# A change to a kernel

A Trainium2 kernel in Tile. Each change is traced through the code before it is run; then its result is given, and at the end why.

## The inputs

From the reference program:

~~~python
D_MODEL = 2048
BATCH = 1
SEQ = 256
DEPTH = 1
CHUNK = 64
N_HEADS_M = 4
HEAD_DIM_M = 256
D_M = N_HEADS_M * HEAD_DIM_M
N_HEADS_SB = 8
HEAD_DIM_SB = 128
D_SB = N_HEADS_SB * HEAD_DIM_SB
CONV_W = 4
D_FF = 5632
D_PLE = 256
Q_BLOCK = 128
ALPHA = (2.0 * DEPTH) ** 0.25
BETA = (8.0 * DEPTH) ** -0.25
LN_EPS = 1e-5
NEG_BIG = -1e30
F_BIAS_LO = 3.0
F_BIAS_HI = 6.0
IN_COLS = 4 * D_M + 2 * N_HEADS_M + 3 * D_SB + 2 * D_MODEL
kernel_name = "hybrid_mlstm_stickbreaking_macaron_deepnorm"
_drawn_inputs = setup_inputs
def setup_inputs(seed: int = 0) -> dict:
    key = jax.random.key(seed)
    ks = jax.random.split(key, 24)
    f32 = jnp.float32
    def nrm(k, shape, scale):
        return jax.random.normal(k, shape, f32) * scale
    col_scale = jnp.concatenate([
        jnp.ones((2 * D_M,), f32), jnp.full((D_M,), BETA, f32),
        jnp.ones((D_M + 2 * N_HEADS_M + 2 * D_SB,), f32), jnp.full((D_SB,), BETA, f32),
        jnp.ones((2 * D_MODEL,), f32)])
    f_bias = jnp.linspace(F_BIAS_LO, F_BIAS_HI, N_HEADS_M, dtype=f32)
    b_gates_m = jnp.concatenate([nrm(ks[5], (DEPTH, N_HEADS_M), 0.1),
                                 f_bias[None, :] + nrm(ks[6], (DEPTH, N_HEADS_M), 0.1)], axis=-1)
    return {
        "x": nrm(ks[0], (BATCH, SEQ, D_MODEL), 1.0),
        "p": nrm(ks[1], (DEPTH, BATCH, SEQ, D_PLE), 1.0),
        "ffn1_w1": nrm(ks[2], (DEPTH, D_MODEL, D_FF), D_MODEL ** -0.5),
        "ffn1_w3": nrm(ks[3], (DEPTH, D_MODEL, D_FF), D_MODEL ** -0.5),
        "ffn1_w2": nrm(ks[4], (DEPTH, D_FF, D_MODEL), BETA * D_FF ** -0.5),
        "ln1_g": 1.0 + nrm(ks[7], (DEPTH, D_MODEL), 0.02),
        "ln1_b": nrm(ks[8], (DEPTH, D_MODEL), 0.02),
        "w_in": nrm(ks[9], (DEPTH, D_MODEL, IN_COLS), D_MODEL ** -0.5) * col_scale,
        "b_gates_m": b_gates_m,
        "conv_m": nrm(ks[10], (DEPTH, CONV_W, 2 * D_M), CONV_W ** -0.5),
        "norm_m": 1.0 + nrm(ks[11], (DEPTH, D_M), 0.02),
        "w_up_m": nrm(ks[12], (DEPTH, D_M, D_MODEL), BETA * D_M ** -0.5),
        "w_up_sb": nrm(ks[13], (DEPTH, D_SB, D_MODEL), BETA * D_SB ** -0.5),
        "w_out": nrm(ks[14], (DEPTH, D_MODEL, D_MODEL), BETA * D_MODEL ** -0.5),
        "ln2_g": 1.0 + nrm(ks[15], (DEPTH, D_MODEL), 0.02),
        "ln2_b": nrm(ks[16], (DEPTH, D_MODEL), 0.02),
        "ffn2_w1": nrm(ks[17], (DEPTH, D_MODEL, D_FF), D_MODEL ** -0.5),
        "ffn2_w3": nrm(ks[18], (DEPTH, D_MODEL, D_FF), D_MODEL ** -0.5),
        "ffn2_w2": nrm(ks[19], (DEPTH, D_FF, D_MODEL), BETA * D_FF ** -0.5),
        "ln3_g": 1.0 + nrm(ks[20], (DEPTH, D_MODEL), 0.02),
        "ln3_b": nrm(ks[21], (DEPTH, D_MODEL), 0.02),
        "w_ple_gate": nrm(ks[22], (DEPTH, D_MODEL, D_MODEL), D_MODEL ** -0.5),
        "w_ple_proj": nrm(ks[23], (DEPTH, D_PLE, D_MODEL), D_PLE ** -0.5),
    }
def setup_inputs(seed=0):
    import zlib
    import numpy as np
    out = dict(_drawn_inputs(seed))
    spreads = {}
    factors = {'ln1_g': 3.088,
     'ln1_b': 2.885,
     'norm_m': 8.0,
     'ln2_g': 3.022,
     'ln2_b': 3.196,
     'ln3_g': 3.201,
     'ln3_b': 3.073}
    for name, (base, spread) in spreads.items():
        noise = np.random.default_rng([zlib.crc32(name.encode()), seed]).standard_normal(out[name].shape)
        drawn = base * np.exp(spread * noise) if base else spread * noise
        out[name] = jnp.asarray(drawn.astype(out[name].dtype))
    for name, factor in factors.items():
        out[name] = (out[name] * factor).astype(out[name].dtype)
    return out
~~~

## The kernel

This version passes the check below. Parts that the changes do not touch are left out, as marked.

~~~python
import heapq
from contextlib import ExitStack
import concourse.bass as bass
import concourse.tile as tile
from concourse import mybir
from concourse._compat import with_exitstack
F32 = mybir.dt.float32
F32R = mybir.dt.float32r
ACT = mybir.ActivationFunctionType
ALU = mybir.AluOpType
P = 128
S = 256
TT = S // P
D = 2048
FF = 5632
HM, DM = 4, 256
HS, DS = 8, 128
PLE = 256
ALPHA = 2.0 ** 0.25
EPS = 1e-5
COL = 512
RAW_BUFS = 8
SPLIT_BUFS = 6
TEMP_BUFS = 8
BIG_BUFS = 22
PSUM_BUFS = 8
SKEW = 6
WARM = 5
WARM2 = 2
EXTRA = (-6, -3, -2)
ON_POOL = (-6, -2, 3, 8)
DELAY = {
    "form": 2.0, "ln_turn": 5.0, "ln_step": 1.7, "h": 3.0, "mt": 3.2,
    "sbt": 4.6, "g0": 3.0, "g1": 4.0, "g2": 12.0, "cv0": 1.0, "cv1": 3.5, "cv2": 1.3,
    "m0": 3.0, "m1": 0.6, "m2": 0.6, "m3": 4.6, "m4": 4.6, "s0": 6.6, "s1": 6.7, "s2": 5.0,
}
class Sched:
    def __init__(self):
        self.now = 0.0
        self.heap = []
        self.count = 0
    def spawn(self, gen, delay=0.0):
        self.count += 1
        heapq.heappush(self.heap, (self.now + delay, self.count, gen))
    def step(self):
        due, _, gen = heapq.heappop(self.heap)
        try:
            delay = next(gen)
        except StopIteration:
            return
        self.count += 1
        heapq.heappush(self.heap, (max(due, self.now) + delay, self.count, gen))
    def run(self):
        while self.heap and self.heap[0][0] <= self.now + 1e-9:
            self.step()
    def until(self, ready):
        while not ready():
            assert self.heap, "nothing left to run"
            self.step()
class ActT:
    def __init__(self, alloc, forms=None):
        self.alloc = alloc
        self.forms = forms
        self.tiles = {}
        self.left = {}
    def get(self, c, tt):
        if (c, tt) not in self.tiles:
            self.tiles[c, tt] = self.alloc()
            self.left[c, tt] = 4
        return self.tiles[c, tt]
    def mark(self, c, tt, n):
        self.left[c, tt] -= n
    def ready(self, c, tt):
        return self.left.get((c, tt)) == 0
class Raw:
    def __init__(self, src, cols):
        self.src, self.cols, self.tile = src, cols, None
class Weight:
    def __init__(self, raw, loads, frees, make=None):
        self.raw, self.loads, self.frees, self.make = raw, loads, frees, make
        self.cols, self.uses, self.index, self.made = raw.cols, 0, None, False
class Unit:
    def __init__(self, tile, tt, acc, act, chunk, sub, start, stop, done):
        self.tile, self.cols, self.tt, self.acc = tile, tile.cols, tt, acc
        self.act, self.chunk, self.sub = act, chunk, sub
        self.start, self.stop, self.done = start, stop, done
        tile.uses += 1
class Boundary:
    pass
def weave(main, side):
    n = sum(isinstance(u, Unit) for u in main)
    out, at, seen = [], 0, 0
    for u in main:
        out.append(u)
        if isinstance(u, Unit):
            seen += 1
            while at < len(side) and at * n < seen * len(side):
                out.append(side[at])
                at += 1
    return out
def flat(pairs):
    return [u for p in pairs for u in p]
def skewed(pairs):
    return [p[0] for p in pairs] + [p[1] for p in pairs]
@with_exitstack
def kernel_body(
    ctx: ExitStack,
    tc: tile.TileContext,
    x, p, ffn1_w1, ffn1_w3, ffn1_w2, ln1_g, ln1_b, w_in, b_gates_m, conv_m, norm_m,
    w_up_m, w_up_sb, w_out, ln2_g, ln2_b, ffn2_w1, ffn2_w3, ffn2_w2, ln3_g, ln3_b,
    w_ple_gate, w_ple_proj, out,
):
    nc = tc.nc
    x, out = x[0], out[0]
    p = p[0, 0]
    w_in, w_out, w_up_m, w_up_sb = w_in[0], w_out[0], w_up_m[0], w_up_sb[0]
    consts = ctx.enter_context(tc.tile_pool(name="consts", bufs=1))
    res_pool = ctx.enter_context(tc.tile_pool(name="res", bufs=1))
    raw_pool = ctx.enter_context(tc.tile_pool(name="raw", bufs=RAW_BUFS))
    split_pool = ctx.enter_context(tc.tile_pool(name="split", bufs=SPLIT_BUFS))
    big_pool = ctx.enter_context(tc.tile_pool(name="big", bufs=BIG_BUFS))
    temp_pool = ctx.enter_context(tc.tile_pool(name="temp", bufs=TEMP_BUFS))
    small = ctx.enter_context(tc.tile_pool(name="small", bufs=4))
    ps_pool = ctx.enter_context(tc.tile_pool(name="ps", bufs=PSUM_BUFS, space=bass.MemoryType.PSUM))
    ctx.enter_context(tc.manual_schedule())
    sched = Sched()
    temps = [0]
    def temp():
        sched.until(lambda: temps[0] < TEMP_BUFS)
        temps[0] += 1
        return temp_pool.tile([P, COL], F32, name="temp", tag="temp")
    def drop(n=1):
        temps[0] -= n
    def misc(shape):
        return ps_pool.tile(shape, F32, name="ms", tag="ps")
    def big(shape=(P, 1024)):
        return big_pool.tile(list(shape), F32, name="big", tag="big")
    def act_tile():
        return big_pool.tile([P, 2, 4, P], F32R, name="actT", tag="big")
    tables = {ACT.Silu: "silu_and_others", ACT.Sigmoid: "sigmoid_and_others", ACT.Sqrt: "sqrt_and_others",
              ACT.Exp: "natural_log_exp_and_others", ACT.Ln: "natural_log_exp_and_others"}
    table = [None]
    def use_table(func):
        if func in tables and tables[func] != table[0]:
            table[0] = tables[func]
            nc.scalar.preload_act_table_set(table[0])
    def activate(out, in_, func, **kw):
        use_table(func)
        nc.scalar.activation(out, in_, func, **kw)
    ones = consts.tile([P, P], F32, name="ones")
    nc.vector.memset(ones[:], 1.0)
    ident = consts.tile([P, P], F32, name="ident")
    nc.gpsimd.affine_select(ident[:], ones[:], pattern=[[-1, P]], compare_op=ALU.is_equal,
                            fill=0.0, base=0, channel_multiplier=1)
    eps = consts.tile([P, 1], F32, name="eps")
    nc.vector.memset(eps[:], EPS)
    xres = [res_pool.tile([P, D], F32, name=f"xres{t}") for t in range(TT)]
    def load_x(c, t):
        cs = slice(c * COL, (c + 1) * COL)
        nc.sync.dma_start(out=xres[t][:, cs], in_=x[t * P:(t + 1) * P, cs])
    tri = consts.tile([P, P], F32, name="tri")
    nc.gpsimd.affine_select(tri[:], ones[:], pattern=[[-1, P]], compare_op=ALU.is_ge,
                            fill=0.0, base=0, channel_multiplier=1)
    sel = consts.tile([HM, HM, P], F32, name="sel")
    nc.vector.memset(sel[:], 1.0)
    nc.gpsimd.affine_select(sel[:], sel[:], pattern=[[-1, HM], [0, P]], compare_op=ALU.is_equal,
                            fill=0.0, base=0, channel_multiplier=1)
    def split_psum(hi, lo, ps):
        nc.scalar.copy(hi, ps)
        nc.vector.tensor_tensor(out=lo, in0=ps, in1=hi, op=ALU.subtract)
    def transposed(src, act, c, t):
        ps = misc([P, 4, P])
        for k in range(4):
            nc.tensor.transpose(ps[:, k], src[:, k * P:(k + 1) * P], ident[:])
        dst = act.get(c, t)
        split_psum(dst[:, 0], dst[:, 1], ps[:])
        act.mark(c, t, 4)
        if act.forms and all(act.ready(c, h) for h in range(TT)):
            sched.spawn(form_turn(act, c), DELAY["form"])
    def form_turn(act, c):
        a = [temp() for _ in range(TT)]
        for t in range(TT):
            src = act.tiles[c, t]
            nc.vector.tensor_tensor(out=a[t].rearrange("q (k s) -> q k s", s=P), in0=src[:, 0], in1=src[:, 1],
                                    op=ALU.add)
        s12, s34 = temp(), temp()
        l, r = slice(0, 2 * P), slice(2 * P, 4 * P)
        for dst, in0, in1, op in ((s12[:, l], a[1][:, l], a[1][:, r], ALU.add),
                                  (s12[:, r], s12[:, l], a[0][:, l], ALU.subtract),
                                  (s34[:, l], a[0][:, l], a[1][:, l], ALU.subtract),
                                  (s34[:, r], a[0][:, r], s12[:, r], ALU.subtract)):
            nc.vector.tensor_tensor(out=dst, in0=in0, in1=in1, op=op)
        drop(2)
        yield 0.0
        for h, src in enumerate((s12, s34)):
            dst = act.forms.get(c, h)
            split_psum(dst[:, 0], dst[:, 1], src.rearrange("q (k s) -> q k s", s=P))
            drop()
            act.forms.mark(c, h, 4)
    def rows_of(w, r, col0, cols):
        return Raw(w[r:r + 2 * P, col0:col0 + cols].rearrange("(k p) c -> p k c", p=P), cols)
    def plain(raw):
        return Weight(raw, [raw], [raw])
    def group(w, row0, rows, col0, cols, act, done, act0=0):
        n = rows // (2 * P)
        accs = [{} for _ in range(TT)]
        pairs = []
        for i in range(n):
            tile = plain(rows_of(w, row0 + 2 * P * i, col0, cols))
            pairs.append([Unit(tile, t, accs[t], act, act0 + i // 2, 2 * (i % 2),
                               i == 0, i == n - 1, done) for t in range(TT)])
        return pairs
    def seven(wa, wb, rows, col0, cols, act, done):
        n = rows // (4 * P)
        accs = {m: {} for m in range(1, 8)}
        def unit(m, i, tile, src, half, sub):
            return Unit(tile, half, accs[m], src, i, sub, i == 0, i == n - 1, lambda ps, t, m=m: done(m, ps))
        def minus(out, a, b):
            def make():
                nc.vector.tensor_tensor(out=out.tile[:, :, :cols], in0=a.tile[:, :, :cols], in1=b.tile[:, :, :cols],
                                        op=ALU.subtract)
            return make
        units = []
        for m, sub in ((1, 0), (2, 2)):
            for i in range(n):
                units.append(unit(m, i, plain(rows_of(wa, (4 * i + sub) * P, col0, cols)), act, 0, sub))
        for i in range(n):
            b11, b12, b22, b21 = (rows_of(w, (4 * i + sub) * P, col0, cols)
                                  for w, sub in ((wa, 0), (wb, 0), (wb, 2), (wa, 2)))
            units += [
                unit(5, i, Weight(b11, [b11, b12], [], minus(b11, b12, b11)), act.forms, 0, 0),
                unit(7, i, Weight(b12, [b22], [b12], minus(b12, b22, b12)), act.forms, 1, 0),
                unit(6, i, Weight(b11, [], [], minus(b11, b22, b11)), act.forms, 0, 2),
                unit(4, i, Weight(b21, [b21], [b11, b21], minus(b21, b11, b21)), act, 1, 2),
                unit(3, i, Weight(b22, [], [b22]), act.forms, 1, 2),
            ]
        return units
    program = []
    def boundary():
        program.append(Boundary())
    class Norm:
        def __init__(self, g, b, act, after):
            self.g_in, self.b_in, self.act, self.after = g, b, act, after
            self.stats, self.half = {}, {}
        def load(self):
            use_table(ACT.Sqrt)
            self.g, self.b = [big(), big()], [big(), big()]
            for k in range(2):
                ks = slice(k * 1024, (k + 1) * 1024)
                nc.sync.dma_start(out=self.g[k][:], in_=self.g_in[ks].partition_broadcast(P))
                nc.sync.dma_start(out=self.b[k][:], in_=self.b_in[ks].partition_broadcast(P))
        def chunk(self, t, c):
            if t not in self.stats:
                self.stats[t] = small.tile([P, 4, 6], F32, name="stats", tag="stats")
            nc.vector.bn_stats(out=self.stats[t][:, c], in_=xres[t][:, c * COL:(c + 1) * COL])
            if c == 3:
                sched.spawn(self.finish(t))
        def finish(self, t):
            mv = small.tile([P, 2], F32, name="mv", tag="mv")
            nc.vector.bn_aggr(out=mv[:], in_=self.stats[t][:])
            rstd = small.tile([P, 1], F32, name="rstd", tag="rstd")
            activate(rstd[:], mv[:, 1:2], ACT.Sqrt, bias=eps[:, 0:1])
            nc.vector.reciprocal(out=rstd[:], in_=rstd[:])
            for c in range(4):
# ... lines 265 to 268 left out
                nc.vector.tensor_tensor(out=xs, in0=xs, in1=self.g[c // 2][:, gs], op=ALU.mult)
                nc.gpsimd.tensor_tensor(out=xs, in0=xs, in1=self.b[c // 2][:, gs], op=ALU.add)
                sched.spawn(self.turn(t, c), DELAY["ln_turn"])
                yield DELAY["ln_step"]
        def turn(self, t, c):
            xs = xres[t][:, c * COL:(c + 1) * COL]
            transposed(xs, self.act, c, t)
            if self.after:
                self.after(xs)
            return
            yield
    def scaled(xs):
        nc.gpsimd.tensor_scalar(out=xs, in0=xs, scalar1=ALPHA, scalar2=None, op0=ALU.mult)
    def ffn(w1, w3, w2, act, norm, skew=True):
        n = FF // COL
        hT = ActT(act_tile)
        def turn(src, c, t):
            transposed(src, hT, c, t)
            drop()
            return
            yield
        def up(c):
            s = {}
            def gate(ps, t):
                s[t] = temp()
                activate(s[t][:], ps, ACT.Silu)
            def hidden(ps, t):
                nc.vector.tensor_tensor(out=s[t][:], in0=ps, in1=s[t][:], op=ALU.mult)
                sched.spawn(turn(s[t], c, t), DELAY["h"] + 2.0 * t)
            return group(w1, 0, D, c * COL, COL, act, gate), group(w3, 0, D, c * COL, COL, act, hidden)
        def up7(c):
            r, held = {}, {}
            def both(out, a, b, op):
                nc.vector.tensor_tensor(out=out, in0=a, in1=b, op=op)
            def done(m, ps):
                held[m] = ps
                if m == 1:
                    r["u"] = temp()
                    nc.scalar.copy(r["u"][:], ps)
                elif m == 2:
                    r["g0"] = temp()
                    both(r["g0"][:], ps, r["u"][:], ALU.add)
                    activate(r["g0"][:], r["g0"][:], ACT.Silu)
                elif m == 6:
                    u, v, z = r["u"], temp(), temp()
                    both(u[:], ps, u[:], ALU.add)
                    both(v[:], held[5], u[:], ALU.add)
                    both(u[:], held[7], u[:], ALU.add)
                    both(z[:], held[5], u[:], ALU.add)
                    r["v"], r["z"] = v, z
                elif m == 4:
                    u, z = r["u"], r["z"]
                    both(u[:], u[:], ps, ALU.subtract)
                    activate(u[:], u[:], ACT.Silu)
                elif m == 3:
                    u, v, z = r["u"], r["v"], r["z"]
                    both(v[:], ps, v[:], ALU.add)
                    both(v[:], v[:], r["g0"][:], ALU.mult)
                    both(z[:], z[:], u[:], ALU.mult)
                    drop(2)
                    sched.spawn(turn(v, c, 0), DELAY["h"])
                    sched.spawn(turn(z, c, 1), DELAY["h"] + 2.0)
            return seven(w1, w3, D, c * COL, COL, act, done)
        def down(c, m):
            pairs = []
            for g in range(D // COL):
                def add(ps, t, g=g):
                    xs = xres[t][:, g * COL:(g + 1) * COL]
                    nc.vector.scalar_tensor_tensor(out=xs, in0=ps, scalar=0.5, in1=xs,
                                                   op0=ALU.mult, op1=ALU.add)
                    if c + m == n:
                        norm.chunk(t, g)
                pairs += group(w2, c * COL, m * COL, g * COL, COL, hT, add, c)
            return pairs
        gate, hidden = up(0)
        program.extend((skewed(gate[:SKEW]) if skew else flat(gate[:SKEW])) + flat(gate[SKEW:]))
        gate2, hidden2 = up(2)
        program.extend(weave(flat(hidden + gate2 + down(0, 1) + hidden2), up7(1)))
        for c in range(4, n - 1, 2):
            gate, hidden = up(c)
            program.extend(weave(flat(gate + down(c - 3, 2) + hidden), up7(c - 1)))
        gate, hidden = up(n - 1)
        mid = down(n - 4, 2)
        program.extend(weave(flat(gate + hidden + mid[:12]), up7(n - 2)))
        program.append(norm.load)
        program.extend(flat(mid[12:] + down(n - 2, 1)))
        tail = down(n - 1, 1)
        program.extend(flat(tail[:-SKEW]) + skewed(tail[-SKEW:]))
        boundary()
    xT = ActT(act_tile, ActT(act_tile))
    def start(c, t):
        xs = xres[t][:, c * COL:(c + 1) * COL]
        transposed(xs, xT, c, t)
        scaled(xs)
        return
        yield
    x1T = ActT(act_tile)
    norm1 = Norm(ln1_g[0], ln1_b[0], x1T, None)
    ffn(ffn1_w1[0], ffn1_w3[0], ffn1_w2[0], xT, norm1, skew=False)
    st = {}
    flags = set()
    def mixer_setup():
        raw = temp()
        nc.sync.dma_start(out=raw[0:64, 0:P], in_=conv_m[0].rearrange("j (b q) -> (j b) q", q=P))
        st["cw"] = small.tile([P, 64], F32, name="cw", bufs=1)
        st["bi"] = small.tile([HM, 1], F32, name="bi", bufs=1)
        st["bf"] = small.tile([HM, 1], F32, name="bf", bufs=1)
        bg = b_gates_m[0].rearrange("(a h) -> a h", h=HM)
        nc.sync.dma_start(out=st["bi"][:], in_=bg[0].rearrange("(h o) -> h o", o=1))
        nc.sync.dma_start(out=st["bf"][:], in_=bg[1].rearrange("(h o) -> h o", o=1))
        def later():
            yield 4.0
            ps = misc([P, 64])
            nc.tensor.transpose(ps[:], raw[0:64, 0:P], ident[0:64, 0:64])
            nc.vector.tensor_copy(out=st["cw"][:], in_=ps[:])
            drop()
            flags.add("cw")
        sched.spawn(later())
    def wait(*names):
        while not all(f in flags for f in names):
            yield 0.6
    sq0 = 2 * DM * HM + 2 * DM * HM + 2 * HM
    def sb_columns(ps, t, first, count):
        for which in range(3):
# ... lines 393 to 397 left out
            if which == 2:
                if (name, t) not in st:
                    st[name, t] = big()
                cs = slice((lo - 16) * DS, (hi - 16) * DS)
                nc.scalar.copy(st[name, t][:, cs], src)
                flags.update((name, t, h - 16) for h in range(lo, hi))
            else:
                stage = temp()
                nc.scalar.copy(stage[:, :(hi - lo) * DS], src)
                sched.spawn(sb_turn(name, t, stage, lo - 8 * which, hi - lo), DELAY["sbt"])
    def sb_turn(name, t, stage, h0, n):
        ps = misc([P, 4, P])
# ... lines 410 to 420 left out
        flags.update((name, t, h) for h in range(h0, h0 + n))
# ... lines 422 to 424 left out
    def gates_done(ps, t):
        stage_g[t] = small.tile([P, 2 * HM], F32, name="gst", tag="gst", bufs=2)
        nc.scalar.copy(stage_g[t][:], ps[:, 0:2 * HM])
        sb_columns(ps[:, 2 * HM:], t, 0, 2)
        if t == TT - 1:
            sched.spawn(gates(), DELAY["g0"])
    def gates():
        ps = misc([HM, 2, S])
# ... lines 433 to 442 left out
        activate(sp, sp, ACT.Ln, bias=ones[0:HM, 0:1])
        yield DELAY["g1"]
        nc.vector.scalar_tensor_tensor(out=zf, in0=zf, scalar=0.0, in1=sp, op0=ALU.min, op1=ALU.subtract)
        nc.vector.tensor_tensor_scan(out=sp, data0=ones[0:HM, 0:1].broadcast_to([HM, S]), data1=zf,
                                     initial=0.0, op0=ALU.mult, op1=ALU.add)
        nc.vector.tensor_tensor(out=ig, in0=ig, in1=sp, op=ALU.subtract)
# ... lines 449 to 451 left out
        st["M"] = zf
        yield DELAY["g2"]
        ps = misc([P, 2, TT, HM])
        for k, src in enumerate((ig, sp)):
            for t in range(TT):
                nc.tensor.transpose(ps[:, k, t], src[:, t * P:(t + 1) * P], ident[0:HM, 0:HM])
        st["a"] = small.tile([P, TT, HM], F32, name="aT", bufs=1)
        st["em"] = small.tile([P, TT, HM], F32, name="em", bufs=1)
# ... lines 460 to 462 left out
    def qk_done(which, g):
        stage = {}
        def done(ps, t):
            stage[t] = temp()
            nc.scalar.copy(stage[t][:], ps)
            if t == TT - 1:
                sched.spawn(conv(which, g, stage), DELAY["cv0"])
        return done
    def conv(which, g, stage):
        yield from wait("cw")
        for e in range(2):
            h = 2 * g + e
            ps = misc([P, 2, S])
            for k in range(2):
                for t in range(TT):
                    nc.tensor.transpose(ps[:, k, t * P:(t + 1) * P],
                                        stage[t][:, (2 * e + k) * P:(2 * e + k + 1) * P], ident[:])
            if ("qk", h) not in st:
                st["qk", h] = big_pool.tile([P, 2, 2, S], F32, name="qk", tag="big")
            acc = temp().rearrange("q (k s) -> q k s", s=S)
            for k in range(2):
                b = 8 * which + 2 * h + k
                w = lambda j: st["cw"][:, j * 16 + b:j * 16 + b + 1]
                activate(acc[:, k], ps[:, k], ACT.Copy, scale=w(3))
                for j in range(3):
                    d = 3 - j
                    nc.vector.scalar_tensor_tensor(out=acc[:, k, d:], in0=ps[:, k, :S - d], scalar=w(j),
                                                   in1=acc[:, k, d:], op0=ALU.mult, op1=ALU.add)
            yield DELAY["cv1"]
            activate(st["qk", h][:, which], acc[:], ACT.Silu)
            drop()
            flags.add(("qk", which, h))
            yield DELAY["cv2"]
        drop(2)
    def v_done(g):
        def done(ps, t):
            if ("v", t) not in st:
                st["v", t] = big((P, HM, DM + 1))
                nc.vector.memset(st["v", t][:, :, DM:], 1.0)
            nc.scalar.copy(st["v", t][:, 2 * g:2 * g + 2, 0:DM], ps.rearrange("q (h d) -> q h d", d=DM))
            flags.add(("v", t, g))
        return done
    def load_norm_m():
        st["nm"] = big()
        nc.sync.dma_start(out=st["nm"][:], in_=norm_m[0].partition_broadcast(P))
    def mo_done(g):
        def done(ps, t):
            if ("mo", t) not in st:
                st["mo", t] = big()
            cs = slice(g * COL, (g + 1) * COL)
            activate(st["mo", t][:, cs], ps, ACT.Sigmoid)
            nc.gpsimd.tensor_tensor(out=st["mo", t][:, cs], in0=st["mo", t][:, cs],
                                    in1=st["nm"][:, cs], op=ALU.mult)
            flags.add(("mo", t, g))
        return done
    ymT, ysbT = ActT(act_tile), ActT(act_tile)
    def diag(tl):
        return tl[:, 0:512].rearrange("q (a s) -> q a s", s=S)[:, :, 0:P]
    def mlstm(h):
        yield from wait("gates", ("qk", 0, h), ("qk", 1, h), ("v", 0, h // 2), ("v", 1, h // 2))
        d = temp()
        ps = misc([P, S])
        nc.tensor.matmul(ps[:], sel[:, h], st["M"], start=True, stop=True)
        for s in range(2):
            activate(d[:, 256 * s:256 + P * s], ps[:, P * s:], ACT.Exp, scale=-1.0,
                                 bias=st["a"][:, s, h:h + 1])
        nc.gpsimd.affine_select(diag(d), diag(d), pattern=[[0, 2], [1, P]], compare_op=ALU.is_ge,
                                fill=0.0, base=0, channel_multiplier=-1)
        yield DELAY["m0"]
        q, k = st["qk", h][:, 0], st["qk", h][:, 1]
        ps = misc([P, 3 * P])
        for s in range(2):
            for b in range(2):
                nc.tensor.matmul(ps[:, 256 * s:256 + P * s], k[:, b, s * P:(s + 1) * P], q[:, b, s * P:],
                                 start=(b == 0), stop=(b == 1))
        nc.vector.scalar_tensor_tensor(out=d[:, 0:3 * P], in0=ps[:], scalar=DM ** -0.5, in1=d[:, 0:3 * P],
                                       op0=ALU.mult, op1=ALU.mult)
        yield DELAY["m1"]
        mv = small.tile([P, TT, 2], F32, name="hmv", tag="hmv")
        r = small.tile([P, TT], F32, name="hr", tag="hr")
        hs = temp().rearrange("q (t e) -> q t e", t=TT)
        for t in range(TT):
            ps = misc([P, DM + 1])
            for s in range(t + 1):
                off = s * 256 + (t - s) * P
                nc.tensor.matmul(ps[:], d[:, off:off + P], st["v", s][:, h], start=(s == 0), stop=(s == t))
            nc.vector.tensor_scalar(out=r[:, t:t + 1], in0=ps[:, DM:], scalar1=-1.0, scalar2=st["em"][:, t, h:h + 1],
                                    op0=ALU.mult, op1=ALU.max)
            nc.vector.tensor_tensor(out=r[:, t:t + 1], in0=ps[:, DM:], in1=r[:, t:t + 1], op=ALU.max)
            nc.vector.reciprocal(out=r[:, t:t + 1], in_=r[:, t:t + 1])
            activate(hs[:, t], ps[:, 0:DM], ACT.Copy, scale=r[:, t:t + 1])
            yield DELAY["m2"]
        drop()
        for t in range(TT):
            stats = small.tile([P, 6], F32, name="hst", tag="hst")
            nc.vector.bn_stats(out=stats[:], in_=hs[:, t])
            nc.vector.bn_aggr(out=mv[:, t], in_=stats[:])
        rstd = small.tile([P, TT, 1], F32, name="hrs", tag="hrs")
        activate(rstd[:], mv[:, :, 1:2], ACT.Sqrt, bias=eps[:, 0:1])
        yield DELAY["m3"]
        yield from wait(("mo", 0, h // 2), ("mo", 1, h // 2))
        nc.vector.reciprocal(out=rstd[:], in_=rstd[:])
        for t in range(TT):
            nc.vector.tensor_scalar(out=hs[:, t], in0=hs[:, t], scalar1=mv[:, t, 0:1], scalar2=rstd[:, t],
                                    op0=ALU.subtract, op1=ALU.mult)
            nc.vector.tensor_tensor(out=hs[:, t], in0=hs[:, t], in1=st["mo", t][:, h * DM:(h + 1) * DM], op=ALU.mult)
        yield DELAY["m4"]
        for t in range(TT):
            ps = misc([P, 2, P])
            for b in range(2):
                nc.tensor.transpose(ps[:, b], hs[:, t, b * P:(b + 1) * P], ident[:])
            dst = ymT.get(h // 2, t)
            bs = slice(2 * (h % 2), 2 * (h % 2) + 2)
# ... lines 576 to 578 left out
    def stick(h):
        yield from wait(*[(n, t, h) for n in ("sq", "sk", "sv") for t in range(TT)])
        q, k = st["sq", "T", h // 4][:, h % 4], st["sk", "T", h // 4][:, h % 4]
        ps = misc([P, 3 * P])
        for s in range(2):
            nc.tensor.matmul(ps[:, 256 * s:256 + P * s], k[:, s * P:(s + 1) * P], q[:, s * P:], start=True, stop=True)
        z, sp = temp(), temp()
        n = slice(0, 3 * P)
# ... lines 587 to 592 left out
        nc.gpsimd.affine_select(diag(sp), diag(sp), pattern=[[0, 2], [1, P]], compare_op=ALU.is_gt,
                                fill=0.0, base=0, channel_multiplier=-1)
        yield DELAY["s1"]
        ps = misc([P, 3 * P])
# ... lines 597 to 600 left out
        nc.gpsimd.affine_select(diag(z), diag(z), pattern=[[0, 2], [1, P]], compare_op=ALU.is_gt,
                                fill=0.0, base=0, channel_multiplier=-1)
        drop()
        yield DELAY["s2"]
        ps = misc([P, S])
# ... lines 606 to 613 left out
    def in_sequence(gens):
        for g in gens:
            yield from g
# ... lines 617 to 639 left out
    def gate_done(g, half):
        def done(ps, t):
            if (g, t) not in gt:
                gt[g, t] = big()
            activate(gt[g, t][:, half * COL:(half + 1) * COL], ps, ACT.Sigmoid)
        return done
    def up_done(g, half):
        def done(ps, t):
            a = gt[g, t][:, half * COL:(half + 1) * COL]
            nc.vector.tensor_tensor(out=a, in0=ps, in1=a, op=ALU.mult)
            if half:
                m = gt[g, t][:, 0:COL]
                nc.vector.tensor_tensor(out=m, in0=m, in1=a, op=ALU.add)
                if g == 3:
                    sched.spawn(merge_turn(g, t), DELAY["mt"])
        return done
    def merge_turn(g, t):
        transposed(gt[g, t], mergedT, g, t)
        return
        yield
    def branch(g, half):
        return flat(group(w_in, 0, D, ga0 + half * D + g * COL, COL, x1T, gate_done(g, half)))
    def ups(g):
        return (flat(group(w_up_m, 0, HM * DM, g * COL, COL, ymT, up_done(g, 0)))
                + flat(group(w_up_sb, 0, HS * DS, g * COL, COL, ysbT, up_done(g, 1))))
    program.extend(branch(0, 0) + branch(0, 1) + branch(1, 0) + branch(1, 1))
    program.extend(ups(0) + ups(1))
    program.extend(branch(2, 0) + branch(2, 1) + ups(2))
    program.extend(branch(3, 0) + branch(3, 1))
    program.append(lambda: [sched.spawn(merge_turn(g, t), 1.0 + 2.0 * g + t) for g in range(3) for t in range(TT)])
    program.extend(ups(3))
    x2T = ActT(act_tile, ActT(act_tile))
    norm2 = Norm(ln2_g[0], ln2_b[0], x2T, scaled)
    def out_done(g):
        def done(ps, t):
            xs = xres[t][:, g * COL:(g + 1) * COL]
            nc.vector.scalar_tensor_tensor(out=xs, in0=xs, scalar=ALPHA, in1=ps, op0=ALU.mult, op1=ALU.add)
            norm2.chunk(t, g)
        return done
    for g in range(4):
        pairs = group(w_out, 0, D, g * COL, COL, mergedT, out_done(g))
        if g == 3:
            program.extend(flat(pairs[:-SKEW]) + skewed(pairs[-SKEW:]))
        else:
            program.extend(flat(pairs))
        if g == 1:
            program.append(norm2.load)
    boundary()
    x3T = ActT(act_tile)
    norm3 = Norm(ln3_g[0], ln3_b[0], x3T, None)
    ffn(ffn2_w1[0], ffn2_w3[0], ffn2_w2[0], x2T, norm3)
    pT = ActT(act_tile)
    proj = {}
    def load_p():
        for t in range(TT):
            raw = temp()
            nc.sync.dma_start(out=raw[:, 0:PLE], in_=p[t * P:(t + 1) * P])
            sched.spawn(turn_p(raw, t), 8.0)
    def turn_p(raw, t):
        ps = misc([P, 2, P])
        for k in range(2):
            nc.tensor.transpose(ps[:, k], raw[:, k * P:(k + 1) * P], ident[:])
        dst = pT.get(0, t)
        split_psum(dst[:, 0, 0:2], dst[:, 1, 0:2], ps[:])
        pT.mark(0, t, 4)
        drop()
        return
        yield
    def proj_done(g):
        def done(ps, t):
            if (g // 2, t) not in proj:
                proj[g // 2, t] = big()
            nc.scalar.copy(proj[g // 2, t][:, (g % 2) * COL:(g % 2 + 1) * COL], ps)
        return done
    def ple_done(c0, n):
        def done(ps, t):
            cs = slice(c0, c0 + n)
            y = temp()[:, :n]
            activate(y, ps, ACT.Sigmoid)
            nc.vector.tensor_tensor(out=y, in0=y, in1=proj[c0 // 1024, t][:, c0 % 1024:c0 % 1024 + n], op=ALU.mult)
            nc.vector.tensor_tensor(out=y, in0=y, in1=xres[t][:, cs], op=ALU.add)
            nc.sync.dma_start(out=out[t * P:(t + 1) * P, cs], in_=y)
            drop()
        return done
    at = len(program) - 40
    program.insert(at, load_p)
    for g in range(4):
        program.extend(flat(group(w_ple_proj[0], 0, PLE, g * COL, COL, pT, proj_done(g))))
    for c0, n in ((0, COL), (512, COL), (1024, COL), (1536, 256), (1792, 256)):
        program.extend(flat(group(w_ple_gate[0], 0, D, c0, n, x3T, ple_done(c0, n))))
    def warm(n):
        ps = misc([P, P])
        for _ in range(n):
            nc.tensor.matmul(ps[:], ones[:], ones[:], start=True, stop=True)
    warm(WARM)
    weights, on_pool, extra = [], set(), set()
    for u in program:
        if isinstance(u, Boundary):
            extra.update(len(weights) + k for k in EXTRA)
            on_pool.update(len(weights) + k for k in ON_POOL)
        elif isinstance(u, Unit) and u.tile.index is None:
            u.tile.index = len(weights)
            weights.append(u.tile)
    raws = [r for w in weights for r in w.loads]
    splits = {}
    pos = {"load": 0, "split": 0, "at": 0, "raw": 0}
    def pieces(j):
        return [slice(0, 1), slice(1, 2)] if j == 0 else [slice(0, 2)]
    def loads(most=len(raws)):
        while pos["load"] < most and pos["raw"] < RAW_BUFS:
            j = pos["load"]
            r = raws[j]
            r.tile = raw_pool.tile([P, 2, COL], F32, name="raw", tag="raw")
            for ks in pieces(j):
                nc.sync.dma_start(out=r.tile[:, ks, :r.cols], in_=r.src[:, ks])
                if j == 0 and ks.start == 0:
                    load_x(0, 1)
            pos["load"] += 1
            pos["raw"] += 1
    def make(j):
        if j == len(weights):
            return
        w = weights[j]
        if w.make and not w.made and all(r.tile is not None for r in w.loads):
            w.make()
            w.made = True
    def split_one():
        j = pos["split"]
        w = weights[j]
        make(j)
        assert w.made or not w.make
        r = w.raw.tile[:, :, :w.cols]
        if j in extra:
            splits[j] = [big_pool.tile([P, 2, COL], F32R, name="big", tag="big") for _ in range(2)]
        else:
            both = split_pool.tile([P, 2, 2, COL], F32R, name="split", tag="split")
            splits[j] = [both[:, 0], both[:, 1]]
        hi, lo = (h[:, :, :w.cols] for h in splits[j])
        engine = nc.gpsimd if j in on_pool else nc.vector
        for ks in pieces(j):
            nc.scalar.copy(hi[:, ks], r[:, ks])
            make(j + 1)
            engine.tensor_tensor(out=lo[:, ks], in0=r[:, ks], in1=hi[:, ks], op=ALU.subtract)
        pos["split"] += 1
        pos["raw"] -= len(w.frees)
        for r in w.frees:
            r.tile = None
        loads()
    def splits_due():
        live = sum(j not in extra for j in splits)
        most = pos["at"] + 3 if pos["at"] < 8 else len(weights)
        while pos["split"] < most and (live < SPLIT_BUFS or pos["split"] in extra):
            live += pos["split"] not in extra
            split_one()
    for c in range(4):
        if c == 0:
            load_x(0, 0)
            loads(1)
        for t in range(TT):
            if c:
                load_x(c, t)
            sched.spawn(start(c, t), max(0.01 * t, 5.2 * c + 1.3 * t - 2.6))
        loads(2 * c + 2)
    sched.run()
    split_one()
    sched.now = 0.02
    sched.run()
    splits_due()
    warm(WARM2)
    for u in program:
        if isinstance(u, Boundary):
            continue
        if not isinstance(u, Unit):
            u()
            continue
        sched.until(lambda: u.act.ready(u.chunk, u.tt))
        j = u.tile.index
        pos["at"] = max(pos["at"], j)
        while pos["split"] <= j:
            split_one()
        if u.start:
            u.acc["ps"] = ps_pool.tile([P, COL], F32, name="mm", tag="ps")
        ps = u.acc["ps"][:, :u.cols]
        a, w = u.act.tiles[u.chunk, u.tt], splits[j]
        for k in range(2):
            hi, lo = a[:, 0, u.sub + k], a[:, 1, u.sub + k]
            first, last = u.start and k == 0, u.stop and k == 1
            nc.tensor.matmul(ps, hi, w[0][:, k, :u.cols], start=first, stop=False)
            nc.tensor.matmul(ps, hi, w[1][:, k, :u.cols], start=False, stop=False)
            nc.tensor.matmul(ps, lo, w[0][:, k, :u.cols], start=False, stop=last)
        sched.now += 6 * 0.2161 * u.cols / COL
        u.tile.uses -= 1
# ... lines 832 to 838 left out
_INS = ["x", "p", "ffn1_w1", "ffn1_w3", "ffn1_w2", "ln1_g", "ln1_b", "w_in", "b_gates_m", "conv_m", "norm_m",
        "w_up_m", "w_up_sb", "w_out", "ln2_g", "ln2_b", "ffn2_w1", "ffn2_w3", "ffn2_w2", "ln3_g", "ln3_b",
        "w_ple_gate", "w_ple_proj"]
_OUTS = [((1, S, D), "float32")]
def kernel(**inputs):
# ... lines 844 to 848 left out
    for name in _INS:
        a = np.ascontiguousarray(inputs[name])
        arrays[f"in_{name}_dram"] = a
        args.append(nc.dram_tensor(f"in_{name}_dram", a.shape, mybir.dt.from_np(a.dtype), kind="ExternalInput").ap())
    for i, (shape, dtype) in enumerate(_OUTS):
        dt = mybir.dt.from_np(np.dtype(dtype))
        args.append(nc.dram_tensor(f"out_{i}_dram", shape, dt, kind="ExternalOutput").ap())
# ... lines 856 to 860 left out
~~~

## The check

Each version is built for the chip and then run in the instruction-level simulator with its race detector on. The run must end, and the outputs must be finite and agree with the reference within bounds. A version can fail by a data race, a semaphore race, a deadlock, NaN or inf, wrong values, a read of memory that it has not written, or a refusal by the build. The simulator fills memory that was never written with NaN and refuses most reads of bytes that still belong to an earlier tile. Tile gives a tile its slot at its first write; tiles of one tag take their slots in the order in which the code first writes them, while other ready work may be reordered; a deadlock over slots is found when the kernel is built. The race detector takes semaphore waits and drains, with what follows from them, as order. Queue order serves between TensorE's matmuls and transposes, except in the row-tile case below; on another engine it does not order a compute instruction's write after an earlier compute instruction's read, whatever the distance. It also counts as data races, when nothing orders them, two engines on one PSUM bank and 32-partition quadrant, reads included; two matmuls from different row tiles of one tiling mode into one bank and quadrant; and two Pool instructions in which different Q7 cores both read or both write the same 16 partitions, the cores being counted from each operand's start partition. A wait on an engine's compute instruction covers its earlier compute instructions. Most reads of SBUF or PSUM bytes last written under another tensor's name are refused, padding included.

## Change 1, to the kernel above

~~~diff
--- before.py
+++ after.py
@@ -19,18 +19,18 @@
 ALPHA = 2.0 ** 0.25
 EPS = 1e-5
 COL = 512
-RAW_BUFS = 8
-SPLIT_BUFS = 6
+PAGES = 43
 TEMP_BUFS = 8
-BIG_BUFS = 22
+RAW_FFN, RAW_MIX, RAW_EDGE = 8, 5, 6
+SPLIT_FFN, SPLIT_MIX, SPLIT_EDGE = 6, 6, 9
+EDGE = 6
 PSUM_BUFS = 8
 SKEW = 6
 WARM = 5
 WARM2 = 2
-EXTRA = (-6, -3, -2)
 ON_POOL = (-6, -2, 3, 8)
 DELAY = {
-    "form": 2.0, "ln_turn": 5.0, "ln_step": 1.7, "h": 3.0, "mt": 3.2,
+    "form": 18.0, "ln_turn": 5.0, "ln_step": 1.7, "h": 3.0, "mt": 3.2,
     "sbt": 4.6, "g0": 3.0, "g1": 4.0, "g2": 12.0, "cv0": 1.0, "cv1": 3.5, "cv2": 1.3,
     "m0": 3.0, "m1": 0.6, "m2": 0.6, "m3": 4.6, "m4": 4.6, "s0": 6.6, "s1": 6.7, "s2": 5.0,
 }
@@ -86,7 +86,8 @@
         self.start, self.stop, self.done = start, stop, done
         tile.uses += 1
 class Boundary:
-    pass
+    def __init__(self, mixer):
+        self.mixer = mixer
 def weave(main, side):
     n = sum(isinstance(u, Unit) for u in main)
     out, at, seen = [], 0, 0
@@ -116,9 +117,7 @@
     w_in, w_out, w_up_m, w_up_sb = w_in[0], w_out[0], w_up_m[0], w_up_sb[0]
     consts = ctx.enter_context(tc.tile_pool(name="consts", bufs=1))
     res_pool = ctx.enter_context(tc.tile_pool(name="res", bufs=1))
-    raw_pool = ctx.enter_context(tc.tile_pool(name="raw", bufs=RAW_BUFS))
-    split_pool = ctx.enter_context(tc.tile_pool(name="split", bufs=SPLIT_BUFS))
-    big_pool = ctx.enter_context(tc.tile_pool(name="big", bufs=BIG_BUFS))
+    page_pool = ctx.enter_context(tc.tile_pool(name="page", bufs=PAGES))
     temp_pool = ctx.enter_context(tc.tile_pool(name="temp", bufs=TEMP_BUFS))
     small = ctx.enter_context(tc.tile_pool(name="small", bufs=4))
     ps_pool = ctx.enter_context(tc.tile_pool(name="ps", bufs=PSUM_BUFS, space=bass.MemoryType.PSUM))
@@ -134,9 +133,9 @@
     def misc(shape):
         return ps_pool.tile(shape, F32, name="ms", tag="ps")
     def big(shape=(P, 1024)):
-        return big_pool.tile(list(shape), F32, name="big", tag="big")
+        return page_pool.tile(list(shape), F32, name="big", tag="page")
     def act_tile():
-        return big_pool.tile([P, 2, 4, P], F32R, name="actT", tag="big")
+        return page_pool.tile([P, 2, 4, P], F32R, name="actT", tag="page")
     tables = {ACT.Silu: "silu_and_others", ACT.Sigmoid: "sigmoid_and_others", ACT.Sqrt: "sqrt_and_others",
               ACT.Exp: "natural_log_exp_and_others", ACT.Ln: "natural_log_exp_and_others"}
     table = [None]
@@ -161,10 +160,6 @@
     tri = consts.tile([P, P], F32, name="tri")
     nc.gpsimd.affine_select(tri[:], ones[:], pattern=[[-1, P]], compare_op=ALU.is_ge,
                             fill=0.0, base=0, channel_multiplier=1)
-    sel = consts.tile([HM, HM, P], F32, name="sel")
-    nc.vector.memset(sel[:], 1.0)
-    nc.gpsimd.affine_select(sel[:], sel[:], pattern=[[-1, HM], [0, P]], compare_op=ALU.is_equal,
-                            fill=0.0, base=0, channel_multiplier=1)
     def split_psum(hi, lo, ps):
         nc.scalar.copy(hi, ps)
         nc.vector.tensor_tensor(out=lo, in0=ps, in1=hi, op=ALU.subtract)
@@ -176,7 +171,7 @@
         split_psum(dst[:, 0], dst[:, 1], ps[:])
         act.mark(c, t, 4)
         if act.forms and all(act.ready(c, h) for h in range(TT)):
-            sched.spawn(form_turn(act, c), DELAY["form"])
+            sched.spawn(form_turn(act, c), DELAY["form"] + 5.0 * c)
     def form_turn(act, c):
         a = [temp() for _ in range(TT)]
         for t in range(TT):
@@ -236,8 +231,8 @@
             ]
         return units
     program = []
-    def boundary():
-        program.append(Boundary())
+    def boundary(mixer):
+        program.append(Boundary(mixer))
     class Norm:
         def __init__(self, g, b, act, after):
             self.g_in, self.b_in, self.act, self.after = g, b, act, after
@@ -354,7 +349,7 @@
         program.extend(flat(mid[12:] + down(n - 2, 1)))
         tail = down(n - 1, 1)
         program.extend(flat(tail[:-SKEW]) + skewed(tail[-SKEW:]))
-        boundary()
+        boundary(True)
     xT = ActT(act_tile, ActT(act_tile))
     def start(c, t):
         xs = xres[t][:, c * COL:(c + 1) * COL]
@@ -368,6 +363,10 @@
     st = {}
     flags = set()
     def mixer_setup():
+        st["sel"] = big()[0:HM, 0:HM * P].rearrange("q (h s) -> q h s", s=P)
+        nc.vector.memset(st["sel"], 1.0)
+        nc.gpsimd.affine_select(st["sel"], st["sel"], pattern=[[-1, HM], [0, P]], compare_op=ALU.is_equal,
+                                fill=0.0, base=0, channel_multiplier=1)
         raw = temp()
         nc.sync.dma_start(out=raw[0:64, 0:P], in_=conv_m[0].rearrange("j (b q) -> (j b) q", q=P))
         st["cw"] = small.tile([P, 64], F32, name="cw", bufs=1)
@@ -478,7 +477,7 @@
                     nc.tensor.transpose(ps[:, k, t * P:(t + 1) * P],
                                         stage[t][:, (2 * e + k) * P:(2 * e + k + 1) * P], ident[:])
             if ("qk", h) not in st:
-                st["qk", h] = big_pool.tile([P, 2, 2, S], F32, name="qk", tag="big")
+                st["qk", h] = page_pool.tile([P, 2, 2, S], F32, name="qk", tag="page")
             acc = temp().rearrange("q (k s) -> q k s", s=S)
             for k in range(2):
                 b = 8 * which + 2 * h + k
@@ -496,10 +495,9 @@
         drop(2)
     def v_done(g):
         def done(ps, t):
-            if ("v", t) not in st:
-                st["v", t] = big((P, HM, DM + 1))
-                nc.vector.memset(st["v", t][:, :, DM:], 1.0)
-            nc.scalar.copy(st["v", t][:, 2 * g:2 * g + 2, 0:DM], ps.rearrange("q (h d) -> q h d", d=DM))
+            st["v", t, g] = big()[:, 0:2 * (DM + 1)].rearrange("q (h d) -> q h d", d=DM + 1)
+            nc.vector.memset(st["v", t, g][:, :, DM:], 1.0)
+            nc.scalar.copy(st["v", t, g][:, :, 0:DM], ps.rearrange("q (h d) -> q h d", d=DM))
             flags.add(("v", t, g))
         return done
     def load_norm_m():
@@ -522,7 +520,7 @@
         yield from wait("gates", ("qk", 0, h), ("qk", 1, h), ("v", 0, h // 2), ("v", 1, h // 2))
         d = temp()
         ps = misc([P, S])
-        nc.tensor.matmul(ps[:], sel[:, h], st["M"], start=True, stop=True)
+        nc.tensor.matmul(ps[:], st["sel"][:, h], st["M"], start=True, stop=True)
         for s in range(2):
             activate(d[:, 256 * s:256 + P * s], ps[:, P * s:], ACT.Exp, scale=-1.0,
                                  bias=st["a"][:, s, h:h + 1])
@@ -545,7 +543,7 @@
             ps = misc([P, DM + 1])
             for s in range(t + 1):
                 off = s * 256 + (t - s) * P
-                nc.tensor.matmul(ps[:], d[:, off:off + P], st["v", s][:, h], start=(s == 0), stop=(s == t))
+                nc.tensor.matmul(ps[:], d[:, off:off + P], st["v", s, h // 2][:, h % 2], start=(s == 0), stop=(s == t))
             nc.vector.tensor_scalar(out=r[:, t:t + 1], in0=ps[:, DM:], scalar1=-1.0, scalar2=st["em"][:, t, h:h + 1],
                                     op0=ALU.mult, op1=ALU.max)
             nc.vector.tensor_tensor(out=r[:, t:t + 1], in0=ps[:, DM:], in1=r[:, t:t + 1], op=ALU.max)
@@ -684,7 +682,7 @@
             program.extend(flat(pairs))
         if g == 1:
             program.append(norm2.load)
-    boundary()
+    boundary(False)
     x3T = ActT(act_tile)
     norm3 = Norm(ln3_g[0], ln3_b[0], x3T, None)
     ffn(ffn2_w1[0], ffn2_w3[0], ffn2_w2[0], x2T, norm3)
@@ -721,7 +719,7 @@
             nc.sync.dma_start(out=out[t * P:(t + 1) * P, cs], in_=y)
             drop()
         return done
-    at = len(program) - 40
+    at = len(program) - 24
     program.insert(at, load_p)
     for g in range(4):
         program.extend(flat(group(w_ple_proj[0], 0, PLE, g * COL, COL, pT, proj_done(g))))
@@ -732,10 +730,10 @@
         for _ in range(n):
             nc.tensor.matmul(ps[:], ones[:], ones[:], start=True, stop=True)
     warm(WARM)
-    weights, on_pool, extra = [], set(), set()
+    weights, on_pool, edges = [], set(), []
     for u in program:
         if isinstance(u, Boundary):
-            extra.update(len(weights) + k for k in EXTRA)
+            edges.append((len(weights), u.mixer))
             on_pool.update(len(weights) + k for k in ON_POOL)
         elif isinstance(u, Unit) and u.tile.index is None:
             u.tile.index = len(weights)
@@ -743,13 +741,18 @@
     raws = [r for w in weights for r in w.loads]
     splits = {}
     pos = {"load": 0, "split": 0, "at": 0, "raw": 0}
+    def limits(j):
+        if any(abs(j - e) <= EDGE for e, _ in edges):
+            return RAW_EDGE, SPLIT_EDGE
+        mixer = [m for e, m in edges if e <= j][-1:] == [True]
+        return (RAW_MIX, SPLIT_MIX) if mixer else (RAW_FFN, SPLIT_FFN)
     def pieces(j):
         return [slice(0, 1), slice(1, 2)] if j == 0 else [slice(0, 2)]
     def loads(most=len(raws)):
-        while pos["load"] < most and pos["raw"] < RAW_BUFS:
+        while pos["load"] < most and pos["raw"] < limits(pos["split"])[0]:
             j = pos["load"]
             r = raws[j]
-            r.tile = raw_pool.tile([P, 2, COL], F32, name="raw", tag="raw")
+            r.tile = page_pool.tile([P, 2, COL], F32, name="raw", tag="page")
             for ks in pieces(j):
                 nc.sync.dma_start(out=r.tile[:, ks, :r.cols], in_=r.src[:, ks])
                 if j == 0 and ks.start == 0:
@@ -769,11 +772,7 @@
         make(j)
         assert w.made or not w.make
         r = w.raw.tile[:, :, :w.cols]
-        if j in extra:
-            splits[j] = [big_pool.tile([P, 2, COL], F32R, name="big", tag="big") for _ in range(2)]
-        else:
-            both = split_pool.tile([P, 2, 2, COL], F32R, name="split", tag="split")
-            splits[j] = [both[:, 0], both[:, 1]]
+        splits[j] = [page_pool.tile([P, 2, COL], F32R, name="split", tag="page") for _ in range(2)]
         hi, lo = (h[:, :, :w.cols] for h in splits[j])
         engine = nc.gpsimd if j in on_pool else nc.vector
         for ks in pieces(j):
@@ -786,10 +785,8 @@
             r.tile = None
         loads()
     def splits_due():
-        live = sum(j not in extra for j in splits)
         most = pos["at"] + 3 if pos["at"] < 8 else len(weights)
-        while pos["split"] < most and (live < SPLIT_BUFS or pos["split"] in extra):
-            live += pos["split"] not in extra
+        while pos["split"] < most and len(splits) < limits(pos["split"])[1]:
             split_one()
     for c in range(4):
         if c == 0:
~~~

### Trace

1. Hunks in order.
 - Constants: one `PAGES = 43` replaces 8 raw, 6 split and 22 big slots; RAW/SPLIT limits come per region; `EXTRA` goes; `"form"` becomes 18.
 - `Boundary(mixer)` carries a flag.
 - Pools: raw, split and big merge into tag "page"; `big`, `act_tile`, `qk`, raw and split tiles use it.
 - `sel` moves from consts into a page in `mixer_setup`.
 - `form_turn` is spawned at `18 + 5c`.
 - `v` becomes one page per (t, g), holding two heads; `mlstm` indexes `h // 2`, `h % 2`.
 - `load_p` moves from 40 to 24 entries before the end.
 - `limits`, `loads`, `split_one`, `splits_due` use the new limits; a split is two pages.

2. Space, since it is close. Pages: 43 × 4096 = 176128 bytes. `xres`: 16384. `temp`: 8 × 2048 = 16384. Consts: three 512-byte tiles plus `eps` padded to 32, 1568. Sum 210464. Printed small tiles: stats 384, mv 128, rstd 128, cw 256, bi and bf 64, gst 64, hmv, hr, hst and hrs 512, aT and em 64: 1600. Total 212064, against 224 − 16, about 208 KiB, by the Trainium skill's SBUF page. Slack is under 1,000 bytes. Against the old version, weights and big tiles took 32768 + 49152 + 22 × 4128 = 172736 and `sel` 2048, so growth is 1344 bytes. Lines 433 to 442 of `gates` are left out; a small tile there could matter, and none is assumed.

3. Are page shapes equal? Raw [P,2,512], split half [P,2,512], actT [P,2,4,128], qk [P,2,2,256], big [P,1024]: all 4096 bytes. The old [P,4,257] tile, 4112 bytes, is gone; the new v view takes 2 × 257 × 4 = 2056 bytes of a page.

4. Can the shared tag deadlock? A slot is taken at first write, in code order, so a cycle needs more than 43 pages alive in code order, where a page lives until its last access in code. Otherwise every wait points backwards. The regions are counted next.

5. FFN, plain region. Raw at most 8, splits at most 6 × 2 = 12: 20, leaving 23 for activations. `xT` 8 plus forms 8 are 16; `hT` takes 2 per chunk. In the middle trip `down(c - 3, 2)` reads two chunks (4 pages), and the next pair arrives only after it, about 4 in all: 20. The former big pool offered 22, so 23 covers the same allocation order; the later forms only delay allocations at the start.

6. Raw progress. `seven` holds b11, b12, b22, b21: four raws at most before the frees. `RAW_FFN` is 8 and `RAW_EDGE` 6, so the next needed raw is always loaded. In the mixer only `plain` weights occur, one raw each, so 5 suffices. When a limit falls below the live count, `loads` merely skips until `split_one` frees some; the next split's raws are already loaded in order. `assert w.made or not w.make` holds.

7. Second boundary, index e. The tail is `skewed(pairs[-SKEW:])`, so e−6..e−1 stay live through the t=0 pass; with limit 9 splits reach e+2: 18 pages, raw 6, total 24. Alive then: what remains of `mergedT` (at most 8) and norm's 4: 36. At the first FFN2 unit, `pos["split"]` stops at e+7, where the limit is 6: splits e..e+6, 14 pages, and raw up to 8: 22. Norm 4 and x2T 8 give 34; even all 8 forms before norm's release give 42. It fits.

8. First boundary. The tail is `down(n - 1, 1)`: hT chunk 10 (2 pages), norm 4, x1T growing to 8, with 24 weight pages: 38. The index e+7 still lies in the first eight-weight group of the mixer if its groups span D rows; the order is in left-out lines 617 to 639.

9. Mixer middle. Raw 5 plus splits 12 are 17, leaving 26. Against the earlier 22, growth is `sel` 1 and v from 2 to 4: 3, so 25. It fits with one page spare. Approaching the second edge, the raised limits begin at split e−6, while `pos["at"]` is near e−14, inside w_out's 32 weights: mergedT and norm, 12, against 19 free.

10. Temps. `form_turn` takes four at once and now runs amid FFN units. Does it starve in a nested `until`? Main-held temps then: `s[0]`, `s[1]`, and `u`, `g0` from `up7`: 4, plus 4 is 8. Pending turns are due within 5.0, ahead of the next form, spaced by 5c, so `until` steps those, which drop. `up7`'s m=5 unit comes roughly 26 units after the gate group, so main's next gates usually start after the forms; and `sched.until(u.act.ready)` drives any late form. No trapped holder appears, though the margin is thin.

11. `sel`: `nc.vector.memset(st["sel"], 1.0)` writes partitions 0–3, 512 columns; the in-place `affine_select` follows, and Tile orders the two. `st["sel"][:, h]` is [4,128] against `st["M"]` [4,256], same partition start. It is read after `wait("gates", ("qk", 0, h), ...)`; qk waits for "cw", which only `mixer_setup` starts. Its reads stay inside the written bytes.

12. `v`: the memset writes column 256 and the copy 0–255, for both heads; the flag follows. `mlstm` waits on `("v", s, h // 2)` for both s, so `st["v", s, h // 2][:, h % 2]` is fully written: h=3 reads g=1, head 1. Legal SBUF moving operand, 257 columns, under one bank.

13. `load_p`: turn_p is spawned 8.0 later; the first proj unit waits on `pT.ready(0, t)`, whose `mark` follows the split. Closed by `sched.until`.

14. `limits` before any edge gives `[] == [True]`, false, so FFN. `len(splits)` relies on deletion in left-out lines 832 to 838; the old `live` sum relied on it too.

15. Forecast: a pass. The riskiest access is the first write of a page in the mixer and around e, closed by `len(splits) < limits(pos["split"])[1]` and the counts 42 and 42 against 43. The remaining risks are the thin margin of space, then temps or pages exhausted at build.

Verdict before the run: it passes the check (chance of passing: 77 in 100).

### Result

The version passed the check.

## Why change 1 passed

A near version deadlocked:

~~~text
DeadlockException: Deadlock detected!
Tile big_9371 (needed by I-9372, InstActivation from kernel.py::150) is waiting for a slot of tag 'big' (without tag= or offset=, a tile's tag is its name) of pool 'big' (bufs=21); all of that tag's slots are held by actT_5489, actT_5515, actT_5562, actT_5585, actT_5593, actT_5619, actT_5645, actT_5675, actT_7023, actT_7029, actT_7236, actT_7242, actT_8090, actT_8093, actT_8523, actT_8526, big_8426, big_8435, big_8788, big_8797, big_9363.
[cut]
~~~

From that version to this one (the hunks that bear on the fault; 9 others are left out):

~~~diff
--- before.py
+++ after.py
@@ -20,13 +20,13 @@
 EPS = 1e-5
 COL = 512
-RAW_BUFS = 8
-SPLIT_BUFS = 6
-TEMP_BUFS = 7
-BIG_BUFS = 21
+PAGES = 43
+TEMP_BUFS = 8
+RAW_FFN, RAW_MIX, RAW_EDGE = 8, 5, 6
+SPLIT_FFN, SPLIT_MIX, SPLIT_EDGE = 6, 6, 9
+EDGE = 6
 PSUM_BUFS = 8
 SKEW = 6
 WARM = 5
 WARM2 = 2
-EXTRA = (-6, -3, -2)
 ON_POOL = (-6, -2, 3, 8)
 DELAY = {
@@ -117,9 +118,6 @@
     consts = ctx.enter_context(tc.tile_pool(name="consts", bufs=1))
     res_pool = ctx.enter_context(tc.tile_pool(name="res", bufs=1))
-    raw_pool = ctx.enter_context(tc.tile_pool(name="raw", bufs=RAW_BUFS))
-    split_pool = ctx.enter_context(tc.tile_pool(name="split", bufs=SPLIT_BUFS))
-    big_pool = ctx.enter_context(tc.tile_pool(name="big", bufs=BIG_BUFS))
+    page_pool = ctx.enter_context(tc.tile_pool(name="page", bufs=PAGES))
     temp_pool = ctx.enter_context(tc.tile_pool(name="temp", bufs=TEMP_BUFS))
-    v_pool = ctx.enter_context(tc.tile_pool(name="v", bufs=TT))
     small = ctx.enter_context(tc.tile_pool(name="small", bufs=4))
     ps_pool = ctx.enter_context(tc.tile_pool(name="ps", bufs=PSUM_BUFS, space=bass.MemoryType.PSUM))
@@ -136,7 +134,7 @@
         return ps_pool.tile(shape, F32, name="ms", tag="ps")
     def big(shape=(P, 1024)):
-        return big_pool.tile(list(shape), F32, name="big", tag="big")
+        return page_pool.tile(list(shape), F32, name="big", tag="page")
     def act_tile():
-        return big_pool.tile([P, 2, 4, P], F32R, name="actT", tag="big")
+        return page_pool.tile([P, 2, 4, P], F32R, name="actT", tag="page")
     tables = {ACT.Silu: "silu_and_others", ACT.Sigmoid: "sigmoid_and_others", ACT.Sqrt: "sqrt_and_others",
               ACT.Exp: "natural_log_exp_and_others", ACT.Ln: "natural_log_exp_and_others"}
@@ -746,11 +742,16 @@
     splits = {}
     pos = {"load": 0, "split": 0, "at": 0, "raw": 0}
+    def limits(j):
+        if any(abs(j - e) <= EDGE for e, _ in edges):
+            return RAW_EDGE, SPLIT_EDGE
+        mixer = [m for e, m in edges if e <= j][-1:] == [True]
+        return (RAW_MIX, SPLIT_MIX) if mixer else (RAW_FFN, SPLIT_FFN)
     def pieces(j):
         return [slice(0, 1), slice(1, 2)] if j == 0 else [slice(0, 2)]
     def loads(most=len(raws)):
-        while pos["load"] < most and pos["raw"] < RAW_BUFS:
+        while pos["load"] < most and pos["raw"] < limits(pos["split"])[0]:
             j = pos["load"]
             r = raws[j]
-            r.tile = raw_pool.tile([P, 2, COL], F32, name="raw", tag="raw")
+            r.tile = page_pool.tile([P, 2, COL], F32, name="raw", tag="page")
             for ks in pieces(j):
                 nc.sync.dma_start(out=r.tile[:, ks, :r.cols], in_=r.src[:, ks])
@@ -772,9 +773,5 @@
         assert w.made or not w.make
         r = w.raw.tile[:, :, :w.cols]
-        if j in extra:
-            splits[j] = [big_pool.tile([P, 2, COL], F32R, name="big", tag="big") for _ in range(2)]
-        else:
-            both = split_pool.tile([P, 2, 2, COL], F32R, name="split", tag="split")
-            splits[j] = [both[:, 0], both[:, 1]]
+        splits[j] = [page_pool.tile([P, 2, COL], F32R, name="split", tag="page") for _ in range(2)]
         hi, lo = (h[:, :, :w.cols] for h in splits[j])
         engine = nc.gpsimd if j in on_pool else nc.vector
@@ -789,8 +786,6 @@
         loads()
     def splits_due():
-        live = sum(j not in extra for j in splits)
         most = pos["at"] + 3 if pos["at"] < 8 else len(weights)
-        while pos["split"] < most and (live < SPLIT_BUFS or pos["split"] in extra):
-            live += pos["split"] not in extra
+        while pos["split"] < most and len(splits) < limits(pos["split"])[1]:
             split_one()
     for c in range(4):
~~~

The rule comes from the message: a tile first written while its tag's slots are all held waits, and it deadlocks if no holder can be released.

The near version had `BIG_BUFS = 21`. Its message lists 16 `actT` and 5 `big`: likely the eight of `x1T`, four of `ymT`, four of `ysbT`, and `gt` for groups 0, 1 and the first half-sequence of 2. The waiting `big_9371`, first written by an activation, is then likely `gt[2, 1]`, the 22nd. `x1T` is still read by `branch(3, ...)`, `ymT` and `ysbT` by `ups(3)`, and `gt` stays until the `merge_turn` spawned after `branch(3, 1)`. All of these reads come after the waiting write in the code, and the message reports that no holder could go.

Raw and split slots could not help there: they lay in `raw_pool` and `split_pool`. Now all use tag "page" with `PAGES = 43`. At this point the region is the mixer, so `RAW_MIX` and `SPLIT_MIX` allow 5 raws and 6 splits of two pages, 17. The same holders by their code lifetimes reach 8 + 8 + 8 = 24 once `gt[3, t]` exists, 41 in all. `while pos["split"] < most and len(splits) < limits(pos["split"])[1]:` with the raw limit in `loads` keeps prefetching from taking those pages. `sel` and the `v` pages have had their last `mlstm` read by then.

On a chip. No chip run of this version is shown, and a pass in the simulator leaves that open.

The trace in hindsight. The page counts in steps 5 to 9 decided it, with space in step 2, whose 212064 recounts.

Step 9 is loose in "`pos["at"]` is near e−14": six live splits put it at e−13 or e−12, depending on where the left-out lines drop a used split, and nothing turns on it. Step 9 is false in "Against the earlier 22", which takes the pool size for the demand; `x1T`, `ymT`, `ysbT` and `gt` alone reach 24 by step 4's own lifetimes. The old 22 probably sufficed because `branch(3, 1)` releases early `x1T` chunks. So "one page spare" was not shown, and the `gt` peak went uncounted: 24 + 17 = 41.

The pass settles space, page slots and the thin temp margin of step 10. Steps 8 and 14 rested on left-out lines, and step 2 on an uncounted part of `gates`.

To carry over. When separate pools merge into one tag with prefetch limits, count at each phase the tiles held until a late reader, plus the limits' most raws and splits, against the slots. The old pool's size is no count of the old demand.
